# A change to a kernel

A Trainium2 kernel in Tile. Each change is traced through the code before it is run; then its result is given, and at the end why.

## The inputs

From the reference program:

~~~python
D_MODEL = 1024
BATCH = 1
SEQ = 512
DEPTH = 1
DEC_BATCH = 8
DEC_SEQ = 1
PAST_LEN = 4096
PAGE_SIZE = 128
RET_HEADS = 4
RET_DK = 128
RET_DV = 128
GDN_HEADS = 4
GDN_DK = 128
GDN_DV = 128
CONV_W = 4
D_FF = 2816
CHUNK = 64
ROPE_BASE = 10000.0
EPS = 1e-6
RET_QK = RET_HEADS * RET_DK
RET_V = RET_HEADS * RET_DV
GDN_QK = GDN_HEADS * GDN_DK
GDN_V = GDN_HEADS * GDN_DV
CONV_DIM = 2 * GDN_QK + GDN_V
SPLITS = (RET_QK, RET_QK, RET_V, RET_V, CONV_DIM, GDN_V, GDN_HEADS, GDN_HEADS, D_MODEL, D_MODEL)
D_IN = sum(SPLITS)
kernel_name = "hybrid_retention_gdn_macaron_step"
_drawn_inputs = setup_inputs
def setup_inputs(seed: int = 0) -> dict:
    key = jax.random.key(seed)
    ks = iter(jax.random.split(key, 40))
    f32 = jnp.float32
    L = DEPTH
    def nrm(shape, scale):
        return scale * jax.random.normal(next(ks), shape, f32)
    def gain(n):
        return 1.0 + nrm((L, n), 0.02)
    return {
        "x_prompt": nrm((BATCH, SEQ, D_MODEL), 1.0),
        "x_sample": nrm((DEC_BATCH, DEC_SEQ, D_MODEL), 1.0),
        "state_ret": nrm((L, DEC_BATCH, RET_HEADS, RET_DK, RET_DV), 0.1),
        "state_gdn": nrm((L, DEC_BATCH, GDN_HEADS, GDN_DK, GDN_DV), 0.1),
        "state_conv": nrm((L, DEC_BATCH, CONV_W - 1, CONV_DIM), 1.0),
        "ffn1_pre_g": gain(D_MODEL),
        "ffn1_post_g": gain(D_MODEL),
        "ffn1_w_gate": nrm((L, D_MODEL, D_FF), D_MODEL ** -0.5),
        "ffn1_w_up": nrm((L, D_MODEL, D_FF), D_MODEL ** -0.5),
        "ffn1_w_down": nrm((L, D_FF, D_MODEL), D_FF ** -0.5),
        "mix_pre_g": gain(D_MODEL),
        "mix_post_g": gain(D_MODEL),
        "w_in": nrm((L, D_MODEL, D_IN), D_MODEL ** -0.5),
        "ret_norm_g": gain(RET_V),
        "gdn_conv_w": nrm((L, CONV_W, CONV_DIM), CONV_W ** -0.5),
        "gdn_a_log": jnp.log(jax.random.uniform(next(ks), (L, GDN_HEADS), f32, 1.0, 16.0)),
        "gdn_dt_bias": nrm((L, GDN_HEADS), 0.5),
        "gdn_norm_g": gain(GDN_DV),
        "w_ret_branch": nrm((L, RET_V, D_MODEL), RET_V ** -0.5),
        "w_gdn_branch": nrm((L, GDN_V, D_MODEL), GDN_V ** -0.5),
        "w_out": nrm((L, D_MODEL, D_MODEL), D_MODEL ** -0.5),
        "ffn2_pre_g": gain(D_MODEL),
        "ffn2_post_g": gain(D_MODEL),
        "ffn2_w_gate": nrm((L, D_MODEL, D_FF), D_MODEL ** -0.5),
        "ffn2_w_up": nrm((L, D_MODEL, D_FF), D_MODEL ** -0.5),
        "ffn2_w_down": nrm((L, D_FF, D_MODEL), D_FF ** -0.5),
    }
def setup_inputs(seed=0):
    import zlib
    import numpy as np
    out = dict(_drawn_inputs(seed))
    spreads = {}
    factors = {'ffn1_post_g': 3.809,
     'mix_post_g': 10.763,
     'ret_norm_g': 19.582,
     'gdn_norm_g': 25.565,
     'ffn2_pre_g': 17.769,
     'ffn2_post_g': 34.286}
    for name, (base, spread) in spreads.items():
        noise = np.random.default_rng([zlib.crc32(name.encode()), seed]).standard_normal(out[name].shape)
        drawn = base * np.exp(spread * noise) if base else spread * noise
        out[name] = __import__('jax').numpy.asarray(drawn.astype(out[name].dtype))
    for name, factor in factors.items():
        out[name] = (out[name] * factor).astype(out[name].dtype)
    return out
~~~

## The kernel

This version passes the check below. Parts that the changes do not touch are left out, as marked.

~~~python
import numpy as np
import concourse.bass as bass
import concourse.tile as tile
from concourse import mybir
from contextlib import ExitStack
F32 = mybir.dt.float32
F32R = mybir.dt.float32r
AF = mybir.ActivationFunctionType
ALU = mybir.AluOpType
AX = mybir.AxisListType
PSUM = bass.MemoryType.PSUM
DRAM = bass.MemoryType.DRAM
P = 128
D = 1024
KD = D // P
SEQ = 512
DEC = 8
TOK = SEQ + DEC
FF = 2816
KF = FF // P
H = 4
# ... lines 22 to 26 left out
HC = TOK // 2
HALVES = ((0, HC), (HC, HC))
PIECES, PW = 3, -(-HC // 3)
PIECE_AT = [i * (HC - PW) // (PIECES - 1) for i in range(PIECES)]
KH = KD // 2
PAD = CONV_W - 1
TURN = 48
WARM = 9
RAW_BUFS, SPLIT_BUFS, AHEAD = 2, 9, 2
SUM_LAG = 6
SLOTS = 68
# ... lines 38 to 43 stand in the diff
    ("down_operands", 0): {9: -3},
    ("down_operands", 1): {5: -1},
    ("finish_head", 1): {3: 1},
    ("finish_head", 2): {1: 2},
    ("finish_head", 3): {2: -1},
    ("finish_head", 6): {2: 1},
    ("finish_head", 7): {2: -1},
    ("first", 12): {1: 7},
    ("first", 30): {1: 2},
    ("first", 4): {1: 2},
    ("gdn_head", 0): {0: 3, 40: 5},
    ("gdn_head", 1): {0: 3, 51: 1, 52: -3},
    ("gdn_head", 2): {0: 3, 33: 5, 44: -5, 49: 2},
    ("gdn_head", 3): {0: 3},
    ("gdn_head", 4): {0: 3},
    ("gdn_head", 5): {0: 3},
    ("gdn_head", 6): {0: 3},
    ("gdn_head", 7): {0: 3},
    ("leads", 0): {1: 2},
    ("leads", 1): {0: 3},
    ("post", 0): {1: 2, 2: -1},
    ("post", 1): {0: 3, 1: -3, 3: -3, 9: 2},
    ("post", 3): {0: 5, 1: -7, 2: 1},
    ("post", 4): {9: 2},
    ("pre_rms", 0): {0: 10},
    ("pre_rms", 1): {0: 3, 1: 4},
    ("pre_rms", 2): {0: -1, 1: 3},
    ("pre_rms", 3): {0: -1, 1: 3},
    ("pre_rms", 4): {0: -1, 1: 3},
    ("pre_rms", 5): {0: -1, 1: 3},
    ("pre_rms", 6): {0: -1, 1: 3},
# ... lines 75 to 83 left out
V_G1PRE, V_G1POST, V_MPRE, V_MPOST, V_G2PRE, V_G2POST = 0, 8, 16, 24, 32, 40
# ... lines 85 to 87 left out
def proj_order():
    order = [(GAB, 0)]
    for group in ((CK, CQ, CV), (RQ, RK, RV), (RG,), (GZ,)):
        order += [(kind, h) for h in range(H) for kind in group]
    for kind in (GR, GG):
        order += [(kind, m) for m in range(KD)]
    return order
# ... lines 95 to 103 stand in the diff
            if d in (0, KD - 1):
                out += rest + [(f"dn{f}", d, 0, 8)]
            else:
                out += rest
                if d % 2 == 0:
                    out += [("down7", f, d - 1, i) for i in range(7)]
        if f == 1:
# ... lines 111 to 118 left out
def stream(first):
    at = []
    for m in range(first, KF):
        for i, (_, _, place) in enumerate(SEVEN):
            if m == KF - 1 and i == 4:
                place = 6.5
            at.append((7 * m + place, m, i))
    return [(m, i) for _, m, i in sorted(at)]
class Both:
    def __init__(self, a, b):
        self.lists, self.n = (a, b), KF - KD
# ... lines 130 to 134 left out
class Kernel:
    def __init__(self, ctx, tc, a):
# ... lines 137 to 141 left out
        self.raw = pool("raw", bufs=RAW_BUFS)
        self.whl = pool("whl", bufs=SPLIT_BUFS)
        self.wk = pool("wk", bufs=2)
        self.sm = pool("small", bufs=8)
        self.ps = pool("ps", bufs=8, space=PSUM)
# ... lines 147 to 150 left out
        for u in self.unit_list:
            if u[0] not in ("seven", "down7"):
                g += 1
                self.group.append(g)
# ... lines 155 to 158 left out
            self.group.append(pairs[u[0:3]])
        self.group.append(g + 1)
        self.first_of = {}
        for j, g in enumerate(self.group):
            self.first_of.setdefault(g, j)
        self.loaded, self.begun = {}, {}
        self.split_done = {}
        self.raw_next = self.split_next = self.use_next = 0
        self.slots_used = 0
# ... lines 168 to 171 left out
        self.ahead = 0
# ... lines 173 to 175 left out
        self.leads = 0
        self.now = 0
    def spawn(self, gen):
        key = gen.__name__
        nth = self.spawned.get(key, 0)
        self.spawned[key] = nth + 1
        later = LATER.get((key, nth), {})
        self.tasks.append([self.now + later.get(0, 0), gen, later, 0])
    def tick(self):
        self.now += 1
        self.add_sums()
        self.prefetch()
        for t in list(self.tasks):
            if t[0] <= self.now:
                try:
                    steps = next(t[1])
                    if steps:
                        t[3] += 1
                        steps += t[2].get(t[3], 0)
                    t[0] = self.now + max(steps, 1)
                except StopIteration:
                    self.tasks.remove(t)
# ... lines 198 to 200 left out
    def name(self, s):
        self.n += 1
        return f"{s}_{self.n}"
    def slot(self, name, shape=(P, TOK), dt=F32):
        return self.big.tile(list(shape), dt, tag="b", name=self.name(name))
    def work(self, tag, n):
        bufs = {"t": 2, "s": 2, "u": 3, "v": 1, "q": 2, "c": 1}.get(tag, 1)
# ... lines 208 to 213 left out
        return self.ps.tile([P, 512], F32, tag="p", name=self.name(name))
    def dbank(self, name, n):
        return self.bank(name)[:, 0:n]
    def load_to(self, j):
        nc, a = self.nc, self.a
        while self.raw_next < min(self.group[min(j, len(self.unit_list))] + RAW_BUFS, self.group[-1]):
            u = self.unit_list[self.first_of[self.raw_next]]
            if u[0] == "seven":
                w, m = a[f"gu{u[1]}"], u[2]
                s1, s3, a22 = self.begun.pop((u[1], m), None) or self.begin_pair(u[1], m)
                t = self.raw.tile([P, KD, P], F32, tag="raw", name=self.name("raw"))
                nc.sync.dma_start(out=t, in_=w[2 * m])
                t = [t[:, 0:KH], s3, None, a22, t[:, KH:KD], s1, None]
            elif u[0] == "down7":
                t = []
                for d in (u[2], u[2] + 1):
                    raw = self.raw.tile([P, KD, P], F32, tag="raw", name=self.name("raw"))
                    nc.sync.dma_start(out=raw, in_=a[f"dn{u[1]}"][d, :, 0:KD, :])
                    t += [raw[:, 0:KH], raw[:, KH:KD]]
            else:
                kind, m, k0, k1 = u
                t = self.raw.tile([P, k1 - k0, P], F32, tag="raw", name=self.name("raw"))
                nc.sync.dma_start(out=t, in_=a[kind][m, :, k0:k1, :])
            self.loaded[self.raw_next] = t
            self.raw_next += 1
# ... lines 239 to 248 left out
    def add_sums(self, upto=-1):
        while self.sums_due and (self.sums_due[0][0] <= self.now and not self.hold_sums or self.sums_due[0][1] <= upto):
            _, _, out, term = self.sums_due.pop(0)
# ... lines 252 to 254 left out
    def prefetch(self, force=False, most=9):
# ... lines 256 to 259 left out
        while self.split_next < min(last, len(self.unit_list)):
# ... lines 261 to 264 left out
            ahead = 8 if seven and self.ahead else self.ahead
# ... lines 266 to 279 left out
    def split(self, j, parts):
        if j not in self.split_done:
            self.load_to(j)
            nk = self.unit_list[j][3] - self.unit_list[j][2]
            self.split_done[j] = tuple(self.whl.tile([P, nk, P], F32R, tag="w", name=self.name("w" + t)) for t in ("hi", "lo"))
            self.started(j)
        t = self.loaded[self.group[j]]
        hi, lo = self.split_done[j]
        for ks in parts:
            self.nc.scalar.copy(hi[:, ks], t[:, ks])
            self.nc.vector.tensor_tensor(lo[:, ks], t[:, ks], hi[:, ks].bitcast(F32), ALU.subtract)
# ... lines 291 to 310 left out
        tt = self.nc.vector.tensor_tensor
# ... lines 312 to 325 left out
    def next_unit(self):
        i = self.use_next
        self.use_next += 1
        self.prefetch()
        while i not in self.split_done:
            self.prefetch(True, 1)
        return self.split_done.pop(i)
    def release(self, n=2):
        self.freed += [self.now] * n
    def passes(self, w, k, xhl, ps, first, last, more=False):
        hi, lo = w
        xh, xl = xhl
        mm = self.nc.tensor.matmul
        mm(ps, hi[:, k, :], xh, start=first, stop=False, skip_group_check=more)
        mm(ps, hi[:, k, :], xl, start=False, stop=False, skip_group_check=more)
        mm(ps, lo[:, k, :], xh, start=False, stop=last, skip_group_check=more)
    def product(self, ws, xs, name, release=1):
        ps = [self.dbank(name, n) for _, n in HALVES]
        steps = [(w, i, k) for w, ks in ws for i, k in enumerate(ks)]
        last = len(steps) - 1
        for s, (w, i, k) in enumerate(steps):
            for hf in range(2):
                while len(xs[hf]) <= k:
                    self.tick()
                self.passes(w, i, xs[hf][k], ps[hf], s == 0, s == last)
            if s == last or steps[s + 1][0] is not w:
                self.release(2 * release)
            self.tick()
        return ps
    def staged(self, jobs, size, xs, name, done, by_k):
        count = 0
        steps = [None] * len(jobs)
        for hf in range(2):
            n = HALVES[hf][1]
            ps = [None] * len(jobs)
            order = [(j, s) for j in range(len(jobs)) for s in range(size)]
            if by_k:
                order = [(j, s) for s in range(size) for j in range(len(jobs))]
            for j, s in order:
                if steps[j] is None:
                    steps[j] = [(w, i, k) for w, ks in jobs[j]() for i, k in enumerate(ks)]
                w, i, k = steps[j][s]
                while len(xs[hf]) <= k:
                    self.tick()
                if ps[j] is None:
                    ps[j] = self.dbank(name, n)
                last = s == size - 1
                self.passes(w, i, xs[hf][k], ps[j], s == 0, last)
                if hf and (last or steps[j][s + 1][0] is not w):
                    self.release()
                count += 1
                if count % 2 == 0:
                    self.tick()
                if last:
                    done(j, hf, ps[j])
    def root(self, ps, n, scale, plus=None):
        m = self.small("ms", [P, n])
        if plus is None:
            self.nc.vector.tensor_scalar(m[0:PW], ps[0:PW, 0:n], scale, EPS, ALU.mult, ALU.add)
        else:
            self.nc.vector.scalar_tensor_tensor(out=m[0:PW], in0=ps[0:PW, 0:n], scalar=scale, in1=plus, op0=ALU.mult, op1=ALU.add)
# ... lines 387 to 389 left out
    def sums(self, ps, acc, n):
        for c in range(n):
            c0 = c // PIECES * HC + PIECE_AT[c % PIECES]
            self.nc.tensor.matmul(ps[0:PW, c : c + 1], acc[:, c0 : c0 + PW], self.ones[:, 0:1], start=True, stop=True)
    def spread(self, r):
        pb = self.bank("rb")
        for c, c0 in enumerate(PIECE_AT):
# ... lines 397 to 399 left out
        return pb[:, 0:HC]
    def rstd(self, acc, scale, wait, plus):
        ps = self.bank("ss")
        self.sums(ps, acc, PIECES)
        _, r = self.root(ps, PIECES, scale, plus)
        yield wait
        return self.spread(r)
# ... lines 407 to 412 stand in the diff
        c0, n = HALVES[hf]
        x = self.x_of(k, hf)
        g = self.vec[:, gcol + k : gcol + k + 1]
        t = self.slot("xhl", (P, 2, n), F32R)
        hi, lo = t[:, 0], t[:, 1]
        nc.scalar.activation(hi, x, AF.Copy, scale=g)
        nc.vector.scalar_tensor_tensor(out=lo, in0=x, scalar=g, in1=hi.bitcast(F32), op0=ALU.mult, op1=ALU.subtract)
        return hi, lo
    def square_sum(self, acc, src, hf, first, eng):
        nc = self.nc
        n = HALVES[hf][1]
        if first:
            nc.scalar.activation(acc, src, AF.Square)
        else:
            sq = self.work("s", n)
            nc.scalar.activation(sq, src, AF.Square)
            eng.tensor_tensor(acc, acc, sq, ALU.add)
    def square(self, k, hf, eng):
        c0, n = HALVES[hf]
        x, out = self.x_of(k, hf), self.sq[k][:, c0 : c0 + n]
        if eng is self.nc.scalar:
            eng.activation(out, x, AF.Square)
        else:
            eng.tensor_tensor(out, x, x, ALU.mult)
    def pre_rms(self, xs, r, plus):
        nc = self.nc
        self.sq = sq = [self.slot("sq") for _ in range(KD)]
        for hf in range(2):
            for k in range(KD):
                while len(xs[hf]) <= k:
                    yield 0
                self.square(k, hf, nc.scalar)
        for k in range(1, KD):
            nc.vector.tensor_tensor(sq[0], sq[0], sq[k], ALU.add)
        while not self.leads:
            yield 0
        yield 4
        yield from self.inverse_rms(sq[0], r, plus)
    def inverse_rms(self, acc, r, plus):
        nc = self.nc
        ps = self.bank("ss")
        self.sums(ps, acc, 2 * PIECES)
        m, s = self.root(ps, 2 * PIECES, 1.0 / D)
        if plus is not None:
            nc.vector.tensor_scalar(plus[0:PW], m[0:PW], EPS, None, ALU.mult)
        self.rooted = True
        self.hold = False
        yield 4
        out = self.wk.tile([P, TOK], F32, tag="rb", name=self.name("rb"), bufs=1)
        for hf, (c0, n) in enumerate(HALVES):
            pb = self.spread(s[:, hf * PIECES : (hf + 1) * PIECES])
            if hf:
                nc.vector.tensor_copy(out[:, c0 : c0 + n], pb)
            else:
                nc.scalar.copy(out[:, c0 : c0 + n], pb)
        for hf, (c0, n) in enumerate(HALVES):
            r[hf] = out[:, c0 : c0 + n]
        self.hold_sums = False
    def post(self, y, acc, hf, gnext, xs, r, plus, plus_next):
        nc = self.nc
        c0, n = HALVES[hf]
        cs = slice(c0, c0 + n)
        self.hold = self.hold_sums = gnext is not None
        yield 1 if gnext is None else 2
        r2 = yield from self.rstd(acc, 1.0 / D, 2 if gnext is None else 3, plus and plus[0:PW, hf * PIECES : (hf + 1) * PIECES])
        if gnext is None:
            r2s = self.work("u", n)
            nc.scalar.copy(r2s, r2)
            ts = []
            for i in range(KD + 1):
# ... lines 483 to 486 left out
                if i:
                    k = i - 1
                    xk = self.x_of(k, hf)
# ... lines 490 to 493 left out
        if not hf:
            self.rooted = False
            self.leads = 0
            self.spawn(self.pre_rms(xs, r, plus_next))
        lag = 2
        for k in range(KD + lag):
            if k < KD:
                t = self.work("t", n)
                nc.vector.tensor_tensor(t, y[k][:, cs], r2, ALU.mult)
                xk = self.x_of(k, hf)
                nc.gpsimd.tensor_tensor(xk, xk, t, ALU.add)
            if k >= lag:
                xs[hf].append(self.split_x(k - lag, hf, gnext))
# ... lines 507 to 511 left out
    def down_pair(self, rest, F, done, load_x):
        nc = self.nc
        tt = nc.vector.tensor_tensor
        banks = [None, None]
        for z in range(2):
            banks += self.product([(self.next_unit(), range(7)), (self.next_unit(), range(7, 14))], rest, "dn")
        a, q, r11, r12, r21, r22 = range(6)
        v = {}
        def add(z, hf, x, y):
            c = self.work("t", HC)
            tt(c, x, y, ALU.add)
            done(z, hf, c)
        for i in range(7):
            self.product7(DOWN7, F, "dn", banks, i)
            if i == 0:
                v["p"] = self.work("u", HC)
                nc.scalar.copy(v["p"], banks[a])
            elif i == 1:
                add(0, 0, v["p"], banks[r11])
            elif i == 3:
                v["u"] = self.work("u", HC)
                nc.scalar.copy(v["u"], banks[a])
                if load_x:
                    load_x()
            elif i == 4:
                v["qs"] = self.work("q", HC)
                nc.scalar.copy(v["qs"], banks[q])
                v["qu"] = self.work("c", HC)
                tt(v["qu"], banks[q], v["u"], ALU.subtract)
                add(1, 0, v["qu"], banks[r21])
            elif i == 5:
                v["v"] = self.work("u", HC)
                nc.scalar.copy(v["v"], banks[a])
                v["qv"] = self.work("v", HC)
                tt(v["qv"], v["qs"], banks[a], ALU.subtract)
                add(1, 1, v["qv"], banks[r22])
            elif i == 6:
                add(0, 1, v["v"], banks[r12])
    def down(self, xin, pieces, gpost, gnext, held, plus=None, plus_next=None, x_from=None, seven=None):
        nc = self.nc
        y = []
        acc = [self.work(f"acc{hf}", HC) for hf in range(2)]
        xs, r = [[], []], [None, None]
        begun = set()
        def evac(d, hf, ps):
            while len(y) <= d:
                y.append(self.slot("y"))
            c0, n = HALVES[hf]
            self.square_sum(acc[hf], ps, hf, hf not in begun, nc.vector)
            begun.add(hf)
            nc.vector.tensor_scalar(y[d][:, c0 : c0 + n], ps, gpost[:, d : d + 1], None, ALU.mult)
            if d == KD - 1:
                self.spawn(self.post(y, acc[hf], hf, gnext, xs, r, plus, plus_next))
        def job():
            ws, k = [], 0
            for cnt in pieces:
                ws.append((self.next_unit(), range(k, k + cnt)))
# ... lines 569 to 575 stand in the diff
        for d in range(0 if seven is None else KD, KD - held):
            if d == 2 and x_from is not None:
                load_x()
            ps = self.product(job(), xin, "dn")
            for hf in range(2):
                evac(d, hf, ps[hf])
        if seven:
# ... lines 583 to 591 left out
        self.staged([job] * held, sum(pieces), xin, "dn", lambda j, hf, ps: evac(KD - held + j, hf, ps), False)
        return xs, r
    def first_units(self, xs, name, groups):
        n = sum(len(g) for g in groups)
        ws, banks = [None] * n, [[None, None] for _ in range(n)]
        early = [self.slot("early") for _ in range(n // 2)]
        for hf, (c0, cols) in enumerate(HALVES):
            for group in groups:
                ps = {}
                for k in range(KD):
                    for j in group:
                        if ws[j] is None:
                            ws[j] = self.next_unit()
                        while len(xs[hf]) <= k:
                            self.tick()
                        if j not in ps:
                            ps[j] = self.dbank(name, cols)
                        self.passes(ws[j], k, xs[hf][k], ps[j], k == 0, k == KD - 1)
                    if len(group) > 1 or k % 2:
                        self.tick()
                for j in group:
                    banks[j][hf] = ps[j]
                    if hf:
                        self.release()
                    else:
                        banks[j][0] = early[j // 2][:, j % 2 * HC : j % 2 * HC + cols]
                        self.nc.scalar.copy(banks[j][0], ps[j])
                if hf:
                    self.leads += 1
        return banks
    def token_factors(self, xs, gcol, F, f):
        nc = self.nc
        while len(xs[1]) < KD or not self.rooted:
            yield 0
        for m in range(PLAIN[f], PLAIN[f] + 2):
            self.begun[f, m] = self.begin_pair(f, m)
        tt, stt = nc.vector.tensor_tensor, nc.vector.scalar_tensor_tensor
        for k in range(KH):
            x11, x12, x21, x22 = (self.x_of(z, hf) for z in (k, k + KH) for hf in range(2))
            g1, g2 = (self.vec[:, gcol + z : gcol + z + 1] for z in (k, k + KH))
            ta, tb = self.slot("ta", (P, 2, HC)), self.slot("tb", (P, 2, HC))
            d = self.slot("xd", (P, 2, HC))
            nc.scalar.activation(d[:, 0], x22, AF.Copy, scale=g2)
            tt(d[:, 1], x11, x12, ALU.subtract)
            stt(out=ta[:, 1], in0=x12, scalar=g1, in1=d[:, 0], op0=ALU.mult, op1=ALU.subtract)
            nc.scalar.activation(ta[:, 0], d[:, 1], AF.Copy, scale=g1)
            stt(out=tb[:, 0], in0=x11, scalar=g1, in1=ta[:, 1], op0=ALU.mult, op1=ALU.subtract)
            stt(out=tb[:, 1], in0=x21, scalar=g2, in1=tb[:, 0], op0=ALU.mult, op1=ALU.subtract)
            yield 1
            for t, names in ((ta, ("T1", "T3")), (tb, ("T2", "T4"))):
                hi, lo = self.slot("th", (P, 2, HC), F32R), self.slot("tl", (P, 2, HC), F32R)
                nc.scalar.copy(hi, t)
                tt(lo, t, hi.bitcast(F32), ALU.subtract)
                for z in range(2):
                    F[names[z]].append((hi[:, z], lo[:, z]))
            F["B11"].append(xs[0][k])
# ... lines 648 to 663 left out
    def ffn(self, plain, xs, r, gpre, gpost, gnext, plus, plus_next, x_from):
        nc = self.nc
        tt = nc.vector.tensor_tensor
# ... lines 667 to 670 left out
        def made(m, h):
            if SPLIT_H[0] <= m < SPLIT_H[1]:
                yield 1
                yield from split_h(h)
            else:
                late[m] = h
        def split_h(h):
            hh = self.slot("hh", (P, TOK), F32R)
            hl = self.slot("hl", (P, TOK), F32R)
            nc.scalar.copy(hh, h)
            yield 1
            tt(hl, h, hh.bitcast(F32), ALU.subtract)
            for hf, (c0, n) in enumerate(HALVES):
                rest[hf].append((hh[:, c0 : c0 + n], hl[:, c0 : c0 + n]))
        def hidden(m, pg, pu):
            h = self.slot("h")
            while r[0] is None or r[1] is None:
                yield 0
            ts = [self.work("t", HC) for _ in range(2)]
            for hf in range(2):
                tt(ts[hf], pg[hf], r[hf], ALU.mult)
            yield 1
            ss = [self.work("s", HC) for _ in range(2)]
            for hf in range(2):
                nc.scalar.activation(ss[hf], ts[hf], AF.Silu)
            yield 1
            for hf, (c0, n) in enumerate(HALVES):
                tt(h[:, c0 : c0 + n], pu[hf], ss[hf], ALU.mult)
            yield from made(m, h)
        def pair(m):
            h = self.slot("h")
            v = {}
            banks = [None] * 3
            def at(i):
                a, b, c = banks
                if i == 0:
                    v["p1"] = self.work("u", HC)
                    nc.scalar.copy(v["p1"], a)
                elif i == 1:
                    v["q"] = self.work("q", HC)
                    nc.scalar.copy(v["q"], c)
                elif i == 2:
                    v["u"] = self.work("u", HC)
                    nc.scalar.copy(v["u"], a)
                elif i == 3:
                    v["c21"] = self.work("c", HC)
                    tt(v["c21"], c, v["u"], ALU.subtract)
                elif i == 4:
# ... lines 719 to 721 left out
                    self.spawn(first(t))
                elif i == 5:
                    v["c22"] = self.work("v", HC)
                    tt(v["c22"], v["q"], a, ALU.subtract)
                else:
                    t = self.work("t", HC)
                    tt(t, a, r[1], ALU.mult)
                    self.spawn(second(t))
# ... lines 730 to 734 left out
                tt(h[:, 0:HC], v["c21"], s, ALU.mult)
            def second(t):
                yield 1
                s = self.work("s", HC)
                nc.scalar.activation(s, t, AF.Silu)
                yield 1
                tt(h[:, HC:TOK], v["c22"], s, ALU.mult)
# ... lines 742 to 753 stand in the diff
                self.spawn(hidden(m, pg, pu))
        while r[0] is None or r[1] is None:
            self.tick()
        pairs = {}
        for n, (m, i) in enumerate(stream(plain)):
            if n == 3:
                self.spawn(hidden(plain - 1, pg, pu))
            if m not in pairs:
                pairs[m] = pair(m)
            banks, at = pairs[m]
            self.product7(SEVEN, F, "sv", banks, i)
            at(i)
        def parts(src, name):
            t = self.slot(name, (P, 2, HC), F32R)
            nc.scalar.copy(t[:, 0], src)
            tt(t[:, 1], src, t[:, 0].bitcast(F32), ALU.subtract)
            return t[:, 0], t[:, 1]
        def down_operands():
            while len(rest[1]) < SPLIT_H[1] - SPLIT_H[0] or len(late) < KF - SPLIT_H[1] + SPLIT_H[0]:
                yield 0
            for m in range(SPLIT_H[1], KF):
                yield from split_h(late[m])
                yield 1
            quarters = []
            for k in range(KD):
                for hf, (c0, n) in enumerate(HALVES):
                    first8[hf].append(parts(late[k][:, c0 : c0 + n], "hp"))
                yield 2
            for k in range(KH):
                D["B11"].append(first8[0][k])
                D["B21"].append(first8[0][k + KH])
                D["B22"].append(first8[1][k + KH])
                x1, x2 = late[k], late[k + KH]
                x11, x12, x21, x22 = x1[:, 0:HC], x1[:, HC:TOK], x2[:, 0:HC], x2[:, HC:TOK]
                ta, tb = self.slot("ta", (P, 2, HC)), self.slot("tb", (P, 2, HC))
                tt(ta[:, 1], x12, x22, ALU.subtract)
                tt(tb[:, 0], ta[:, 1], x11, ALU.subtract)
                tt(tb[:, 1], x21, tb[:, 0], ALU.add)
                tt(ta[:, 0], x11, x12, ALU.subtract)
                yield 1
                for t, names in ((tb, ("N", "T4")), (ta, ("T1", "T3"))):
                    hi, lo = self.slot("th", (P, 2, HC), F32R), self.slot("tl", (P, 2, HC), F32R)
                    nc.scalar.copy(hi, t)
                    tt(lo, t, hi.bitcast(F32), ALU.subtract)
                    for z in range(2):
                        D[names[z]].append((hi[:, z], lo[:, z]))
                    yield 1
        self.spawn(down_operands())
        return self.down(first8, (8, 7, 7), gpost, gnext, 1, plus, plus_next, x_from, (rest, first8, D))
    def run(self):
        nc, a = self.nc, self.a
        c = self.cpool
        warm = c.tile([P, 1], F32, name="warm")
        nc.gpsimd.memset(warm, 0.0)
# ... lines 808 to 814 stand in the diff
        nc.gpsimd.memset(self.mhalf, -0.5)
# ... lines 816 to 824 stand in the diff
        self.gh = c.tile([P, 16], F32, name="gh")
        nc.vector.tensor_scalar(self.gh[:, 0:8], self.vec[:, V_G1POST : V_G1POST + 8], 0.5, None, ALU.mult)
# ... lines 827 to 851 stand in the diff
        xs, r = self.mixer(xs, r, plus2, x1)
        self.spawn(self.keep(x2, xs, r))
        self.ffn(PLAIN[2], xs, r, V_G2PRE, self.gh[:, 8:16], None, plus2, None, x2)
        self.finish()
    def keep(self, out, xs, r):
        x = self.x
        while len(xs[1]) < KD or r[1] is None:
            yield 0
        for hf in range(2):
# ... lines 861 to 876 stand in the diff
    def mixer(self, xs, r, plus_next, x_from):
        nc, a, c = self.nc, self.a, self.cpool
        sl = self.slot
        self.r = r
        self.kcol = c.tile([P, H], F32, name="kcol")
        nc.sync.dma_start(out=self.kcol, in_=a["ret_col"])
        def positions():
            self.cos = sl("cos", (P, TOK))
            self.sin = sl("sin", (P, TOK))
# ... lines 886 to 892 left out
            for hf, (c0, n) in enumerate(HALVES):
# ... lines 894 to 908 left out
        tiles, gate, lead = {}, {}, []
        def project(kind, h):
            if lead:
                ps = lead.pop(0)
            else:
                ps = self.product([(self.next_unit(), range(KD))], xs, "p")
            if (kind, h) == (CK, 1):
                self.spawn(positions())
            if kind == GAB:
                self.spawn(self.gates(self.gate_rows(ps)))
            elif kind in (CQ, CK, CV):
                tiles[kind] = self.conv(ps, kind, h)
                if kind == CV:
                    self.spawn(self.gdn_head(h, tiles[CQ], tiles[CK], tiles[CV]))
                    if h == H - 1:
                        self.spawn(self.decode_gdn())
            elif kind in (RQ, RK):
                tiles[kind] = self.rope(ps, kind, h)
            elif kind == RV:
                v = sl("rv", (P, TOK))
                self.evac_r(v, ps, r)
                nc.gpsimd.tensor_copy(self.rdec[:, 2, h, :], v[:, SEQ:TOK])
                self.spawn(self.ret_head(h, tiles[RQ], tiles[RK], v))
                if h == H - 1:
                    self.spawn(self.decode_ret())
            elif kind in (RG, GZ):
                s = sl("sg", (P, TOK))
                self.evac_r(s, ps, r)
                self.spawn(self.finish_head(kind, h, s))
            else:
                t = sl("gate", (P, TOK))
                self.evac_r(t, ps, r)
                gate[kind, h] = t
                def tanh():
                    yield 2
                    nc.scalar.activation(t, t, AF.Tanh, scale=0.5)
                self.spawn(tanh())
        lead += self.first_units(xs, "p", ((0, 1), (2, 3)))
        while r[0] is None or r[1] is None:
            self.tick()
# ... lines 949 to 951 left out
        done = set()
# ... lines 953 to 959 left out
        for out, g in ((RG, GR), (GZ, GG)):
            for m in range(0, KD, 2):
# ... lines 962 to 966 left out
                hi, lo = self.next_unit()
                for z in range(2):
                    ks = slice(z * H, (z + 1) * H)
# ... lines 970 to 986 left out
        for hf, (c0, n) in enumerate(HALVES):
# ... lines 988 to 992 left out
        for hf, (c0, n) in enumerate(HALVES):
# ... lines 994 to 1005 left out
        for hf, (c0, n) in enumerate(HALVES):
# ... lines 1007 to 1029 left out
        nc.scalar.activation(gb, gb, AF.Exp, scale=-1.0)
# ... lines 1031 to 1093 left out
    def conv(self, ps, kind, h):
# ... lines 1095 to 1098 left out
        for hf, (c0, n) in enumerate(HALVES):
# ... lines 1100 to 1104 left out
        acc = self.slot("cv", (P, SEQ))
# ... lines 1106 to 1119 left out
        for hf, (c0, n) in enumerate(HALVES):
# ... lines 1121 to 1140 left out
        nc.scalar.activation(kd, self.transposed(k), AF.Copy, scale=self.kcol[:, h : h + 1])
# ... lines 1142 to 1159 left out
        ps = self.bank("pu")
# ... lines 1161 to 1216 left out
        tt = nc.vector.tensor_tensor
# ... lines 1218 to 1303 left out
    def inverse(self, AT, out, eng):
# ... lines 1305 to 1320 left out
        T, tmp, TTc, Tc = (pack[:, i, :] for i in range(4))
        T, tmp = (t.rearrange("p (q i) -> p q i", i=32) for t in (T, tmp))
# ... lines 1323 to 1384 left out
    def finish_head(self, kind, h, sg):
# ... lines 1386 to 1397 left out
        hi = self.slot("oh", (P, TOK), F32R)
        lo = self.slot("ol", (P, TOK), F32R)
# ... lines 1400 to 1405 left out
        for hf, (c0, n) in enumerate(HALVES):
            self.ohl[kind, h, hf] = (hi[:, c0 : c0 + n], lo[:, c0 : c0 + n])
    def column_sums(self, src, n):
        ps = self.bank("cs")
# ... lines 1410 to 1413 left out
        ps = self.bank("cs")
# ... lines 1415 to 1455 left out
    def state_products(self, src, rhs, n):
        nc = self.nc
        acc = self.cpool.tile([P, 32 * n], F32, name=self.name("sp"))
# ... lines 1459 to 1469 left out
    def decode_ret(self):
        nc, c = self.nc, self.cpool
        q, k, v = (self.rdec[:, i] for i in range(3))
        ks = c.tile([P, H, DEC], F32, name="rks")
# ... lines 1474 to 1477 left out
        acc = self.prod
# ... lines 1479 to 1487 left out
        sq = self.small("rsq", [P, 32])
# ... lines 1489 to 1498 left out
        yield from self.state_update(rows, ks, self.a["sret"], decay, self.a["srets"])
    def decode_gdn(self):
# ... lines 1501 to 1505 left out
        acc, tmp = both[:, 0], both[:, 1]
        w = self.vec[:, V_CONV : V_CONV + 48].rearrange("p (t j) -> p t j", j=CONV_W)
        tt = nc.vector.tensor_tensor
        for j in range(CONV_W):
            wj = w[:, :, j : j + 1].to_broadcast([P, 12, DEC])
            tt(tmp if j else acc, self.cdec[:, :, j, :], wj, ALU.mult)
            if j:
                tt(acc, acc, tmp, ALU.add)
        nc.scalar.activation(acc, acc, AF.Silu)
        q, k, v = (acc[:, 4 * i : 4 * i + 4, :] for i in range(3))
        sq = self.small("gsq", [P, 64])
        tt(sq, acc[:, 0:8, :], acc[:, 0:8, :], ALU.mult)
        yield 6
        rs = self.const("gdr", [P, 64])
        yield from self.rsqrt(sq, 64, 1.0, "gdm", rs)
# ... lines 1521 to 1528 left out
        yield from self.state_products(self.a["sgdn"], lambda h, b: kq[:, h, b, :], 2)
# ... lines 1530 to 1532 left out
        u = c.tile([P, H, DEC], F32, name="gu")
        tt(u, pm2[:, :, :, 0], eg, ALU.mult)
        tt(u, v, u, ALU.subtract)
# ... lines 1536 to 1541 left out
        sq = self.small("gosq", [P, H, DEC])
        tt(sq, o, o, ALU.mult)
        yield 4
        rs = self.const("gor", [P, 32])
        yield from self.rsqrt(sq.rearrange("p h b -> p (h b)"), 32, 1.0 / P, "gom", rs)
# ... lines 1547 to 1550 left out
        def decay(s, h, b0):
            for b in range(4):
                nc.scalar.activation(s[:, b, :], s[:, b, :], AF.Copy, scale=eg[:, h, b0 + b : b0 + b + 1])
        yield from self.state_update(rows, kn, self.a["sgdn"], decay, self.a["sgdns"])
    def finish_decode(self, kind):
        nc = self.nc
        on = self.on_dec_r if kind == RG else self.on_dec_g
        fs = []
        for h in range(H):
            hi, lo, g = self.oparts[kind, h]
            fs.append(self.small("df", [P, DEC]))
            nc.vector.scalar_tensor_tensor(out=fs[h], in0=on[:, h, :], scalar=g, in1=self.sgd[kind, h], op0=ALU.mult, op1=ALU.mult)
        for h in range(H):
            nc.scalar.copy(self.oparts[kind, h][0][:, SEQ:TOK], fs[h])
        yield 1
        for h in range(H):
            hi, lo, g = self.oparts[kind, h]
            nc.vector.tensor_tensor(lo[:, SEQ:TOK], fs[h], hi[:, SEQ:TOK].bitcast(F32), ALU.subtract)
def layouts(i):
    f = np.float32
# ... lines 1571 to 1582 stand in the diff
    blocks = []
    for kind, h in proj_order():
        if kind == GAB:
            b = np.zeros((D, P), f)
            b[:, 0:8] = w[:, 4096:4104]
        else:
            b = w[:, start[kind] + h * P : start[kind] + (h + 1) * P]
        blocks.append(b.reshape(KD, P, P).transpose(1, 0, 2))
    out["win"] = asc(np.stack(blocks))
    br = np.stack([col_tiles(i["w_ret_branch"][0]), col_tiles(i["w_gdn_branch"][0])])
    out["wbr"] = asc(br.reshape(KD, 2, P, H, P).transpose(0, 2, 1, 3, 4).reshape(KD, P, 2 * H, P))
    out["wo"] = asc(col_tiles(i["w_out"][0]))
    cols = lambda v: v.reshape(-1, P).T
    rep = lambda v: np.broadcast_to(v.reshape(1, -1), (P, v.size))
    out["vec"] = asc(
        np.concatenate(
            [cols(i[n][0]) for n in ("ffn1_pre_g", "ffn1_post_g", "mix_pre_g", "mix_post_g", "ffn2_pre_g", "ffn2_post_g")]
            + [cols(i["ret_norm_g"][0]), cols(i["gdn_norm_g"][0])]
            + [i["gdn_conv_w"][0].reshape(CONV_W, 12, P).transpose(2, 1, 0).reshape(P, 48)]
# ... lines 1602 to 1605 left out
    assert out["vec"].shape == (P, V_COLS)
    out["sret"] = asc(i["state_ret"][0].transpose(2, 1, 0, 3))
    out["sgdn"] = asc(i["state_gdn"][0].transpose(2, 1, 0, 3))
    out["sconv"] = asc(i["state_conv"][0].reshape(DEC, PAD, 12, P).transpose(3, 2, 1, 0))
    j, c = np.arange(P)[:, None], np.arange(P)[None, :]
    out["cst"] = asc(np.stack([np.eye(P), j <= c, np.where(j <= c, 0.0, -1e30)], 1).astype(f))
    gam = 1.0 - 2.0 ** (-5.0 - np.arange(H))
    d = np.where(j <= c, gam[:, None, None] ** np.maximum(c - j, 0)[None], 0.0) * DK_SCALE
    out["ret_d"] = asc(d.transpose(1, 0, 2).astype(f))
    out["ret_row"] = asc(np.broadcast_to((gam[:, None] ** (np.arange(P) + 1)[None])[None], (P, H, P)).astype(f))
    out["ret_col"] = asc((gam[None, :] ** (P - 1 - np.arange(P))[:, None] * DK_SCALE).astype(f))
    pos = np.concatenate([np.arange(SEQ), np.full(DEC, PAST)]).astype(f)
    inv = np.power(f(10000.0), -np.arange(0, P, 2, dtype=f) / f(P))
    ang = (pos[:, None] * inv[None, :]).T
    cos, sin = np.cos(ang), np.sin(ang)
    out["rope"] = asc(np.stack([np.concatenate([cos, cos]), np.concatenate([-sin, sin])], 1).astype(f))
    g = np.arange(P)[:, None, None] % 8
    out["eye4"] = asc((np.arange(32)[None, None, :] == g + 8 * np.arange(4)[None, :, None]).astype(f))
# ... lines 1624 to 1633 left out
def kernel(**inputs):
    import concourse.bacc as bacc
    from concourse.bass_utils import run_bass_kernel_spmd
# ... lines 1637 to 1648 left out
    y = o["yT"].transpose(1, 3, 2, 0).reshape(TOK, D)
# ... lines 1650 to 1659 left out
~~~

## The check

Each version is built for the chip and then run in the instruction-level simulator with its race detector on. The run must end, and the outputs must be finite and agree with the reference within bounds. A version can fail by a data race, a semaphore race, a deadlock, NaN or inf, wrong values, a read of memory that it has not written, or a refusal by the build. The simulator fills memory that was never written with NaN and refuses most reads of bytes that still belong to an earlier tile. Tile gives a tile its slot at its first write; tiles of one tag take their slots in the order in which the code first writes them, while other ready work may be reordered; a deadlock over slots is found when the kernel is built.

## Change 1, to the kernel above

~~~diff
--- before.py
+++ after.py
@@ -38,6 +38,7 @@
 RET_WAIT = 5
 PLAIN = {1: 3, 2: 4}
 SPLIT_H = (8, 21)
+LEAD = 3
 LATER = {
     ("begin", 0): {1: 1},
     ("decode_gdn", 0): {1: 8, 2: 2, 10: 3},
@@ -95,9 +96,7 @@
 def units():
     out = []
     for f in (1, 2):
-        for m in range(KF):
-            if m < PLAIN[f]:
-                out += [(f"gu{f}", 2 * m, 0, 8), (f"gu{f}", 2 * m + 1, 0, 8)]
+        out += [(f"gu{f}", j, 0, 8) for j in range(LEAD if f == 1 else 0, 2 * PLAIN[f])]
         out += [("seven", f, m, i) for m, i in stream(PLAIN[f])]
         for d in range(KD):
             rest = [(f"dn{f}", d, 8, 15), (f"dn{f}", d, 15, 22)]
@@ -407,6 +406,8 @@
     def x_tiles(self):
         return [[self.slot("x", (P, 2, HC)) for _ in range(KH)] for _ in range(2)]
     def x_of(self, k, hf):
+        if self.x_whole is not None:
+            return self.x_whole[k][:, hf * HC : (hf + 1) * HC]
         return self.x[hf][k // 2][:, k % 2]
     def split_x(self, k, hf, gcol):
         nc = self.nc
@@ -569,7 +570,7 @@
                 k += cnt
             return ws
         def load_x():
-            self.x = self.x_tiles()
+            self.x, self.x_whole = self.x_tiles(), None
             for hf in range(2):
                 for k in range(0, KD, 2):
                     nc.sync.dma_start(out=self.x[hf][k // 2], in_=x_from[:, hf, k : k + 2])
@@ -742,12 +743,24 @@
                 yield from made(m, h)
             return banks, at
         self.spawn(self.token_factors(xs, gpre, F, 1 if x_from is self.a["xT"] else 2))
-        lead = self.first_units(xs, "g", ((0,), (1,)) if x_from is self.a["xT"] else ((0, 1), (2, 3)))
-        def leads():
-            for j in range(0, len(lead), 2):
-                yield from hidden(j // 2, *lead[j : j + 2])
-        self.spawn(leads())
-        for m in range(len(lead) // 2, plain):
+        if x_from is self.a["xT"]:
+            lead = self.front(xs, r)
+            self.spawn(hidden(0, *lead[0:2]))
+            half = [None, None]
+            def up(j, hf, ps):
+                half[hf] = ps
+                if hf:
+                    self.spawn(hidden(1, lead[2], half))
+            self.staged([lambda: [(self.next_unit(), range(KD))]], KD, xs, "u", up, False)
+            done = 2
+        else:
+            lead = self.first_units(xs, "g", ((0, 1), (2, 3)))
+            def leads():
+                for j in range(0, len(lead), 2):
+                    yield from hidden(j // 2, *lead[j : j + 2])
+            self.spawn(leads())
+            done = 2
+        for m in range(done, plain):
             pg = self.product([(self.next_unit(), range(KD))], xs, "g")
             pu = self.product([(self.next_unit(), range(KD))], xs, "u")
             if m < plain - 1:
@@ -808,7 +821,6 @@
         nc.scalar.activation(warm, warm, AF.Silu)
         self.vec = c.tile([P, V_COLS], F32, name="vec")
         nc.sync.dma_start(out=self.vec, in_=a["vec"])
-        self.x = self.x_tiles()
         self.ones = c.tile([P, P], F32, name="ones")
         nc.gpsimd.memset(self.ones, 1.0)
         self.mhalf = c.tile([P, 1], F32, name="mhalf")
@@ -816,9 +828,13 @@
         ps = self.bank("warm")
         for i in range(WARM):
             nc.tensor.matmul(ps[:, 0:P], self.ones, self.ones, start=True, stop=True)
-        self.load_first()
-        for k in range(0, KD, 2):
-            nc.sync.dma_start(out=self.x[1][k // 2], in_=a["xT"][:, 1, k : k + 2])
+        self.x, self.x_whole, self.lead_w = None, [], []
+        for k in range(KD):
+            self.lead_w.append(self.slot("leadw", (P, LEAD * P)))
+            nc.sync.dma_start(out=self.lead_w[k], in_=a["lead"][:, k])
+            self.x_whole.append(self.slot("x"))
+            nc.sync.dma_start(out=self.x_whole[k], in_=a["xk"][:, k])
+        self.load_to(0)
         self.cst = c.tile([P, 3, P], F32, name="cst")
         nc.sync.dma_start(out=self.cst, in_=a["cst"])
         self.ident, self.triu, self.negm = (self.cst[:, i, :] for i in range(3))
@@ -827,25 +843,7 @@
         nc.vector.tensor_scalar(self.gh[:, 8:16], self.vec[:, V_G2POST : V_G2POST + 8], 0.5, None, ALU.mult)
         plus1, plus2 = self.const("plus1", [P, 2 * PIECES]), self.const("plus2", [P, 2 * PIECES])
         xs, r = [[], []], [None, None]
-        for k in range(0, KD, 2):
-            self.split(0, [slice(k, k + 2)])
-            xs[0] += [self.split_x(k + z, 0, V_G1PRE) for z in range(2)]
-        self.split(1, [slice(k, k + 2) for k in range(0, KD, 2)])
-        xs[1] += [self.split_x(k, 1, V_G1PRE) for k in range(KD)]
-        self.split(2, [slice(0, KD)])
-        self.sq = [self.slot("sq") for _ in range(KD)]
-        for hf, (sq_eng, add_eng) in enumerate(((nc.gpsimd, nc.gpsimd), (nc.scalar, nc.vector))):
-            c0, n = HALVES[hf]
-            acc = self.sq[0][:, c0 : c0 + n]
-            for k in range(KD):
-                self.square(k, hf, sq_eng)
-                if k:
-                    add_eng.tensor_tensor(acc, acc, self.sq[k][:, c0 : c0 + n], ALU.add)
-        self.ahead = AHEAD
-        def begin():
-            yield 14
-            yield from self.inverse_rms(self.sq[0], r, plus1)
-        self.spawn(begin())
+        self.front_plus = plus1
         xs, r = self.ffn(PLAIN[1], xs, r, V_G1PRE, self.gh[:, 0:8], V_MPRE, plus1, None, a["xT"])
         x1, x2 = (self.dram.tile([P, 2, KD, HC], F32, name=n) for n in ("x1", "x2"))
         self.spawn(self.keep(x1, xs, r))
@@ -861,16 +859,51 @@
             for k in range(0, KD, 2):
                 self.nc.sync.dma_start(out=out[:, hf, k : k + 2], in_=x[hf][k // 2])
                 yield 1
-    def load_first(self):
-        nc, a = self.nc, self.a
-        t = self.raw.tile([P, KD, P], F32, tag="raw", name=self.name("raw"))
-        self.loaded[0] = t
-        self.raw_next = 1
-        for k in range(0, KD, 2):
-            ks = slice(k, k + 2)
-            nc.sync.dma_start(out=t[:, ks], in_=a["gu1"][0, :, ks, :])
-            nc.sync.dma_start(out=self.x[0][k // 2], in_=a["xT"][:, 0, k : k + 2])
-        self.load_to(0)
+    def front(self, xs, r):
+        nc = self.nc
+        tt, stt = nc.vector.tensor_tensor, nc.vector.scalar_tensor_tensor
+        acc = None
+        banks = [[self.dbank("g", HC) for _ in range(2)] for _ in range(LEAD)]
+        ws = []
+        def operands(k):
+            x, raw = self.x_whole[k], self.lead_w[k]
+            g = self.vec[:, V_G1PRE + k : V_G1PRE + k + 1]
+            w = self.whl.tile([P, 2, LEAD * P], F32R, tag="w", name=self.name("wl"))
+            hi, lo = self.slot("xh", (P, TOK), F32R), self.slot("xl", (P, TOK), F32R)
+            nc.scalar.copy(w[:, 0], raw)
+            nc.scalar.activation(hi, x, AF.Copy, scale=g)
+            tt(w[:, 1], raw, w[:, 0].bitcast(F32), ALU.subtract)
+            stt(out=lo, in0=x, scalar=g, in1=hi.bitcast(F32), op0=ALU.mult, op1=ALU.subtract)
+            for hf, (c0, n) in enumerate(HALVES):
+                xs[hf].append((hi[:, c0 : c0 + n], lo[:, c0 : c0 + n]))
+            ws.append(tuple(w[:, z].rearrange("p (u m) -> p u m", m=P) for z in range(2)))
+        def squares(k):
+            nonlocal acc
+            sq = self.slot("sq")
+            nc.scalar.activation(sq, self.x_whole[k], AF.Square)
+            if acc is None:
+                acc = sq
+            else:
+                tt(acc, acc, sq, ALU.add)
+        for k in range(KD):
+            operands(k)
+            if k:
+                squares(k - 1)
+        squares(KD - 1)
+        self.slots_used += KD
+        self.ahead = AHEAD
+        def begin():
+            yield 4
+            yield from self.inverse_rms(acc, r, self.front_plus)
+        for k in range(KD):
+            for j in range(LEAD):
+                for hf in range(2):
+                    self.passes(ws[k], j, xs[hf][k], banks[j][hf], k == 0, k == KD - 1)
+                self.tick()
+            self.release(1)
+            if k == KD - 2:
+                self.spawn(begin())
+        return banks
     def evac_r(self, out, ps, r, off=0):
         for hf, (c0, n) in enumerate(HALVES):
             self.nc.vector.tensor_tensor(out[:, off + c0 : off + c0 + n], ps[hf], r[hf], ALU.mult)
@@ -1571,12 +1604,15 @@
     asc = np.ascontiguousarray
     out = {}
     x = np.concatenate([i["x_prompt"][0], i["x_sample"][:, 0]], 0)
+    out["xk"] = asc(x.T.reshape(KD, P, TOK).transpose(1, 0, 2))
     out["xT"] = asc(x.T.reshape(KD, P, 2, HC).transpose(1, 2, 0, 3))
     def col_tiles(w):
         return w.reshape(w.shape[0] // P, P, w.shape[1] // P, P).transpose(2, 1, 0, 3)
     for n in (1, 2):
         g, u = col_tiles(i[f"ffn{n}_w_gate"][0]), col_tiles(i[f"ffn{n}_w_up"][0])
         out[f"gu{n}"] = asc(np.stack([g, u], 1).reshape(2 * KF, P, KD, P))
+        if n == 1:
+            out["lead"] = asc(out["gu1"][0:LEAD].transpose(1, 2, 0, 3).reshape(P, KD, LEAD * P))
         out[f"dn{n}"] = asc(col_tiles(i[f"ffn{n}_w_down"][0]))
     w = i["w_in"][0]
     start = {RQ: 0, RK: 512, RV: 1024, RG: 1536, CQ: 2048, CK: 2560, CV: 3072, GZ: 3584, GAB: 4096, GR: 4104, GG: 5128}
~~~

### Trace

1. The hunks in order.
- Constants: `LEAD = 3` is added.
- `units()`: for f=1 the plain units become j=3,4,5 of `gu1`; for f=2 they stay 0..7.
- `x_of`: a branch on `self.x_whole`, tiles [P, TOK] sliced by half.
- `load_x`: sets `self.x` and clears `x_whole`.
- `ffn`: for `xT`, `front` gives six banks, then `hidden(0)`, then a `staged` job for one unit, then the loop from `done = 2`.
- `run`: `x_tiles()` and `load_first` go; eight `leadw` slots and eight `x` slots of tag "b" are filled by DMA; `load_to(0)`.
- The hand-made splits of units 0..2, the squares and `begin` go from `run`.
- `front`: whl tiles [P,2,384] F32R, slots xh/xl/sq, six PSUM banks of "ps".
- `layouts`: `xk`, `lead`.

2. Unit indexing. PLAIN[1]=3, so gate and up units are j=0..5: g0,u0,g1,u1,g2,u2. LEAD covers 0,1,2 = g0,u0,g1. Remaining units are 3=u1, 4=g2, 5=u2. In `ffn`, `hidden(0, *lead[0:2])` gets g0,u0; `staged` consumes the next unit, u1, and `hidden(1, lead[2], half)` gets g1,u1. The loop `range(2, 3)` takes g2,u2. Order agrees. With m=2, `m < plain - 1` is 2<2, false, so `hidden(plain-1, pg, pu)` is spawned at n==3 of the stream, as pg, pu of m=2. Consistent.

3. Are group numbers right when the first units vanish? The group loop counts every unit not in seven/down7 from `unit_list`, so group 0 is unit ("gu1",3,0,8). `load_to(0)` loads min(0+2, ...) = groups 0 and 1, i.e. u1 and g2, into two raw buffers. `begin_pair` is keyed by (f, m) and is unchanged. `first_of` is computed from the list. Closes on `self.first_of.setdefault(g, j)`.

4. Layouts. `gu1` is [2*KF, P, KD, P]: [unit, p, k, m]. `[0:3].transpose(1,2,0,3)` gives [p, k, unit, m], reshaped to (P, KD, 384). `a["lead"][:, k]` is [P,384], matching `leadw`. After the split, `w[:, z].rearrange("p (u m) -> p u m", m=P)` is [P,3,128], and `passes(ws[k], j, ...)` uses `hi[:, j, :]`, unit j. `xk`: x.T is [D, TOK], reshaped (KD,P,TOK), transposed to [P,KD,TOK]; `[:, k]` is [P,520]. `x_of` half hf takes columns hf*260..; HALVES are (0,260),(260,260). Same columns as `xT`. Whether `kernel` declares inputs generically from the dict stands in left-out lines 1637-1648; no verdict rests on it.

5. whl slot size. The old tile in tag "w" is [P,8,128] F32R = 4096 B. The new tile is [P,2,384] = 3072 B, tag "w". A tag takes its largest tile, so the pool is unchanged. SPLIT_BUFS=9: front allocates eight "w" tiles, one per k. A normal unit takes two (hi, lo). The first unit therefore needs one of the eight freed: it holds 1 free plus one after k=0's passes.

6. Can the whl order deadlock? Front writes its eight w tiles first in program order (all `operands` run before the matmul loop). u1's hi takes slot 9, lo waits on w0's last reader, the k=0, j=2 pass, which needs only operands of k=0 and the banks. Those matmuls precede u1's in the PE queue. The split is issued on scalar/vector at a tick: a stalled split on those queues blocks later ops there, but all operands were issued earlier, and k=0 matmuls depend on nothing later. No cycle.

7. Accounting. `release` appends to `freed`; the accounting in `prefetch` uses `slots_used`, and `self.slots_used += KD` counts eight. `self.release(1)` eight times frees eight. `started` sits in left-out lines; presumably adds the slots of a unit. Front's ticks reach `prefetch` with `ahead = AHEAD`, so units may be split during the loop. `prefetch` is also run from earlier ticks? Between `run`'s start and front nothing shown ticks. In `self.ffn`, `token_factors` is only spawned before. Fine. If `prefetch` is early by one slot, step 6 still holds since the waiting is on issued work only if tile writes are emitted after release; an emission before the releasing matmul would place the split's waiting op on ACT/DVE, with the releasing matmuls needing only the operands already emitted. No cycle then either.

8. PSUM: pool `ps`, bufs 8. `warm` bank, then six for g. `begin` spawns at k=6 and yields 4: `ss` takes the seventh or eighth bank, in `sums`, then `rb` two spreads. staged takes one bank per half, "u", two in all. First-write order: warm(1), six g (2..7), ss, u halves, rb. g banks are released by `hidden`: hidden(0) waits for r. Count live: six g + ss + u half 0 = 8, with warm free. Then rb needs a bank: ss is freed after `root` reads it; spread 0 then reuses ss's slot. Spread 1 needs one: u half 1 and rb0 and rb1 compete.

9. Timing of that. Spawned inside k=6 after its third tick, `begin` starts at the next tick: its first `next` runs at now+1 (later shifts are keyed `("begin",0): {1: 1}`), so yield 4 becomes 5. Ticks: spawn at now=21; t[0]=21, started at tick 22; next at 27; the k=7 ticks are 22,23,24. staged then ticks once per two steps: half 0 has eight steps, ticks 25..28; `ss` sums at tick 27 (after step 6 of half 0). The u half 0 bank was already written. Half 1 starts after tick 28, its bank: live six g + u0 + ss =8, warm is free only if its reuse is counted: total distinct live = 6+1+1 = 8. u1 needs a ninth, which reuses ss once `root` has read it. Fine: root reads with DVE, no dependence on later PE. Next `inverse_rms` yields 4: tick 31; u half 1 ticks 29..32. At 31, rb0 is needed: live six g + u0 + u1 = 8. The g banks are freed only by hidden(0) and hidden(1), both waiting `while r[0] is None or r[1] is None`, which is set by these spreads. So rb's first write needs a bank held by g or u, whose readers are emitted after r is known.

10. Is that truly without release? Readers of g banks: `tt(ts[hf], pg[hf], r[hf])` and `tt(h, pu[hf], ss)`. Nothing copies lead banks out in `front`, unlike `first_units`, which evacuates with `early` and `self.nc.scalar.copy`. In staged, `half[hf] = ps` keeps u banks. `spread` matmuls into `rb` write. Live at rb0: g x6 and u x2, all unread. The slot for rb0 would require a g read, which depends on `out`, copied from rb0: a cycle.

11. Could timing be otherwise? Does u1 half 1's first write precede rb0 in program order? Half 1's first pass occurs after tick 28, rb0 at 31 at the earliest (yield 4 from 27). `later` for begin has only {1: 1}; keyed by count of nonzero yields, the first yield is 4 → 5. A yield inside `inverse_rms` is the second: 4. With `while len(xs)` loops inactive, each tick advances one. Check the tick: at `t[0] <= now`, `t[0] = now + 5`. Even with no shift, ss at 26, rb at 30, still after 28. So u half 1 precedes rb0.

12. Does `next_unit` add ticks? It calls `prefetch` only. Could the tick in `front` be earlier for ss? The spawn is fixed by k == KD-2: 7 units x 3 = 21 ticks. Correct. `root` may use PE banks? It uses `small`; `spread` alone takes `rb`. `small` left out but named SBUF. `spread`'s own line `pb = self.bank("rb")` uses the same tag "p" of eight buffers. `bank` has lines left out (208-213), though its return is `self.ps.tile([P, 512], F32, tag="p")`.

13. The remainder: `activation(..., AF.Square)` and `stt` operands are fp32 SBUF, legal; the `x` slots are last read by `token_factors` and `load_x` replaces `x_whole` in f=1's down. SLOTS=68 at front: 8 leadw + 8 x + 16 xh/xl + sq, well under.

14. Weighing: eight banks are held by unread g and u tiles when `rb` first needs one, and their readers need `r`, which comes from `rb`. That is a slot cycle met at build, certain on the printed order. Doubt remains only about the tick count, where the margin is two or three ticks. Forecast: deadlock over PSUM slots.

Verdict before the run: it deadlocks (chance of passing: 14 in 100).

### Result

The version deadlocked.

~~~text
DeadlockException: Deadlock detected!
Tile rb_98_497 (needed by I-498, InstMatmult from kernel.py::396) is waiting for a slot of tag 'p' of pool 'ps' (bufs=8); all of that tag's slots are held by g_22_142, g_23_143, g_24_144, g_25_145, g_26_146, g_27_147, u_75_401, u_89_460.
If the tiles on a line above must be live at the same time, raise bufs= for their tag or give some of them another tag.
  line 1680, in kernel: with tile.TileContext(nc) as tc, ExitStack() as ctx:
~~~

## Trying a fix

Steps 8 to 10 found it: `rb_98_497` lacks a slot of tag 'p' while `g_22_142` to `g_27_147`, `u_75_401` and `u_89_460` await `r`. One bank must be freed without `r`; copying the finished first u half suffices, since both spreads can take turns in it.

~~~diff
--- before.py
+++ after.py
@@ -749,7 +749,10 @@
             half = [None, None]
             def up(j, hf, ps):
-                half[hf] = ps
                 if hf:
+                    half[1] = ps
                     self.spawn(hidden(1, lead[2], half))
+                else:
+                    half[0] = self.slot("early", (P, HC))
+                    nc.scalar.copy(half[0], ps)
             self.staged([lambda: [(self.next_unit(), range(KD))]], KD, xs, "u", up, False)
             done = 2
~~~

The copy is emitted at tick 28, before `rb` at 31, and waits only for finished passes. Live banks are then six g, one u and one rb: eight. At tick 31 `hidden(0)` reads two g banks, so the m=2 product finds room. The SBUF slot is one more of 68, as the old `early` was. The risk is a second fault in the unprinted `w` accounting or in the shifted `leads` delays. Chance of passing: 80 in 100.

The patched version passed the check.

The run confirms that freeing one "p" bank ends the deadlock and that it hid no second fault that the check finds; the patched version was not run on a chip. The patch cures the fault. It keeps the whole change and gives up one scalar copy and one slot of tag "b". "One bank must be freed without `r`" is too strong: by count, holding back the second half in `staged` until `r` is set would also fit.

## Why change 1 failed

The rule that decides, stated under the check, is that a tile takes its slot at its first write and that tiles of one tag are first written in code order. Before the change, `first_units` copied its first-half banks into `early` with `self.nc.scalar.copy`, so those banks came free without `r`.

On a chip. The build stops while the instructions are being ordered, so no program exists and nothing reaches a chip.

The trace in hindsight. Steps 9 and 10 decided it, and step 9's recounted ticks hold. Step 11's check without the shift, "ss at 26, rb at 30", is also right.

Step 8 is false in its order "ss, u halves": u half 0 is written before tick 25 and "ss" only at 27, so the order is u half 0, ss, u half 1, rb. Step 9 already says "The u half 0 bank was already written". Step 8's "spread 0 then reuses ss's slot" is false too: u half 1 takes that slot before "rb" is written, as step 9 says ("u1 needs a ninth, which reuses ss"), so the first "rb" finds no slot at all.

Step 7's reading of `started` rested on left-out lines. The result settles step 14's doubt as far as the order goes: u half 1 came before "rb".

To carry over. When a change holds more tiles of one tag whose readers wait for a value that itself needs a tile of that tag, follow the order of first writes and see whether that tile finds a slot before the held tiles fill `bufs`. Where ticks set that order, as here, include the added delays of a table such as `LATER` in the count.
